# A change to a kernel

A Trainium2 kernel in raw Bass. Each change is traced through the code before it is run; then its result is given, and at the end why.

## The inputs

From the reference program:

~~~python
D_MODEL = 1024
BATCH = 1
SEQ = 256
DEPTH = 2
D_FF = 2816
HEAD_DIM_A = 64
N_HEADS_A = 8
N_KV_HEADS_A = 2
GROUP_A = N_HEADS_A // N_KV_HEADS_A
WINDOW = 128
BLOCK = 128
N_HEADS_B = 8
Q_LORA_RANK = 256
KV_LORA_RANK = 128
QK_NOPE_DIM = 64
QK_ROPE_DIM = 32
QK_DIM_B = QK_NOPE_DIM + QK_ROPE_DIM
V_DIM_B = 64
ROPE_BASE = 10000.0
WIDTH_A = N_HEADS_A * HEAD_DIM_A
WIDTH_B = N_HEADS_B * V_DIM_B
IN_SPLITS = (WIDTH_A, N_KV_HEADS_A * HEAD_DIM_A, N_KV_HEADS_A * HEAD_DIM_A,
             Q_LORA_RANK, KV_LORA_RANK, QK_ROPE_DIM, D_MODEL, D_MODEL)
IN_WIDTH = sum(IN_SPLITS)
IN_OFFSETS = tuple(int(o) for o in np.cumsum(IN_SPLITS)[:-1])
EPS = 1e-6
NEG = -1e30
kernel_name = "hybrid_swa_sink_mla_gated_macaron"
_drawn_inputs = setup_inputs
def setup_inputs(seed: int = 0) -> dict:
    key = jax.random.key(seed)
    ks = iter(jax.random.split(key, 32))
    L = DEPTH
    def w(shape, fan_in):
        return jax.random.normal(next(ks), shape, jnp.float32) * fan_in ** -0.5
    def gain(shape):
        return 1.0 + 0.02 * jax.random.normal(next(ks), shape, jnp.float32)
    x = jax.random.normal(next(ks), (BATCH, SEQ, D_MODEL), jnp.float32)
    start = jax.random.randint(next(ks), (BATCH, 1), 0, 4096, dtype=jnp.int32)
    positions = start + jnp.arange(SEQ, dtype=jnp.int32)[None, :]
    return {
        "x": x,
        "positions": positions,
        "ffn1_norm": gain((L, D_MODEL)),
        "ffn1_w_gate": w((L, D_MODEL, D_FF), D_MODEL),
        "ffn1_w_up": w((L, D_MODEL, D_FF), D_MODEL),
        "ffn1_w_down": w((L, D_FF, D_MODEL), D_FF),
        "mix_norm": gain((L, D_MODEL)),
        "w_in": w((L, D_MODEL, IN_WIDTH), D_MODEL),
        "swa_q_norm": gain((L, HEAD_DIM_A)),
        "swa_k_norm": gain((L, HEAD_DIM_A)),
        "swa_sinks": 0.5 * jax.random.normal(next(ks), (L, N_HEADS_A), jnp.float32),
        "mla_q_lora_norm": gain((L, Q_LORA_RANK)),
        "mla_w_uq": w((L, Q_LORA_RANK, N_HEADS_B * QK_DIM_B), Q_LORA_RANK),
        "mla_kv_lora_norm": gain((L, KV_LORA_RANK)),
        "mla_w_ukv": w((L, KV_LORA_RANK, N_HEADS_B * (QK_NOPE_DIM + V_DIM_B)), KV_LORA_RANK),
        "mla_q_norm": gain((L, QK_DIM_B)),
        "mla_k_norm": gain((L, QK_DIM_B)),
        "w_branch_a": w((L, WIDTH_A, D_MODEL), WIDTH_A),
        "w_branch_b": w((L, WIDTH_B, D_MODEL), WIDTH_B),
        "w_out": w((L, D_MODEL, D_MODEL), D_MODEL),
        "ffn2_norm": gain((L, D_MODEL)),
        "ffn2_w_gate": w((L, D_MODEL, D_FF), D_MODEL),
        "ffn2_w_up": w((L, D_MODEL, D_FF), D_MODEL),
        "ffn2_w_down": w((L, D_FF, D_MODEL), D_FF),
    }
def setup_inputs(seed=0):
    import zlib
    import numpy as np
    out = dict(_drawn_inputs(seed))
    spreads = {}
    factors = {'ffn1_norm': 4.458,
     'mix_norm': 6.258,
     'swa_q_norm': 8.0,
     'swa_k_norm': 8.0,
     'swa_sinks': 22.968,
     'mla_q_lora_norm': 8.0,
     'mla_kv_lora_norm': 8.0,
     'mla_q_norm': 8.0,
     'mla_k_norm': 8.0,
     'ffn2_norm': 5.159}
    for name, (base, spread) in spreads.items():
        noise = np.random.default_rng([zlib.crc32(name.encode()), seed]).standard_normal(out[name].shape)
        drawn = base * np.exp(spread * noise) if base else spread * noise
        out[name] = __import__('jax').numpy.asarray(drawn.astype(out[name].dtype))
    for name, factor in factors.items():
        out[name] = (out[name] * factor).astype(out[name].dtype)
    return out
~~~

## The kernel

This version passes the check below. Parts that the changes do not touch are left out, as marked.

~~~python
from contextlib import ExitStack
import numpy as np
import concourse.bass as bass
from concourse import mybir
F32 = mybir.dt.float32
F32R = mybir.dt.float32r
I32 = mybir.dt.int32
ALU = mybir.AluOpType
ACT = mybir.ActivationFunctionType
AX = mybir.AxisListType.X
P = 128
D_MODEL, SEQ, DEPTH, D_FF = 1024, 256, 2, 2816
TT = SEQ // P
KC = D_MODEL // P
HALF = 512
HA, DA, GA = 8, 64, 4
HB, NOPE, ROPE, VB = 8, 64, 32, 64
QKB = NOPE + ROPE
# ... lines 19 to 21 left out
SCALE_A = DA ** -0.5
SCALE_B = float(np.float32(QKB ** -0.5))
# ... lines 24 to 28 left out
UQ_COLS = HB * QKB
UKV_COLS = HB * (NOPE + VB)
# ... lines 31 to 34 left out
UKV, UQ, GATE4, BRANCH, OUT = KC + 4, KC + 5, KC + 7, KC + 11, KC + 15
MIX_SLOTS = 3
MIX_COLS = {"proj": PROJ_COLS, "gate": GU_COLS, "uq": UQ_COLS, "ukv": UKV_COLS, "branch": GU_COLS, "out": GU_COLS}
MIX0 = FB
FFN2_0 = FB + len(MIX)
BLOCKS = 2 * FB + len(MIX)
def at_block(kind, j):
# ... lines 42 to 48 stand in the diff
TWO_PI = 2 * np.pi
TWO_PI_PARTS = (6.28125, float(np.float32(TWO_PI - 6.28125) // 2 ** -20 * 2 ** -20), 0.0)
TWO_PI_PARTS = TWO_PI_PARTS[:2] + (float(np.float32(TWO_PI - TWO_PI_PARTS[0] - TWO_PI_PARTS[1])),)
HALF_PI = float(np.float32(np.pi / 2))
PI_IN = 3.1415925
ROUND = 1.5 * 2.0 ** 23
TAB_STEPS = 7 + 2 * 11
V_STEPS = 29
SEGS = 3
class Signal:
    def __init__(self, sem, per_layer, first=0):
        self.sem, self.per_layer, self.first = sem, per_layer, first
    def at(self, layer, k):
        return layer * self.per_layer + (k + 1 + self.first)
def build(nc, x_in, pos_in, cols_in, rows_in, w_ffn, w_proj, w_gate, w_uq, w_ukv, w_branch, w_out,
          masks_in, freq_in, out):
    with ExitStack() as ctx:
# ... lines 66 to 88 left out
        sq = sb("sq", [P, TT * HB * QKB])
# ... lines 90 to 92 left out
        qkB_PT = sb("qkB_PT", [P, 2 * TT * HB * QKB])
        qB = qkB_PT[:, 0:TT * HB * QKB].rearrange("p (t n) -> p t n", t=TT)
        kB = qkB_PT[:, TT * HB * QKB:].rearrange("p (t n) -> p t n", t=TT)
        PT = qkB_PT[:, :].rearrange("p (h n) -> p h n", h=HB)
        qTB = sb("qTB", [QKB, HB, SEQ])
        kTB = sb("kTB", [QKB, HB, SEQ])
        S = sb("S", [P, HB, SEGS * P])
        folded = S[:, :, :].rearrange("p h n -> p (h n)")[:, 4 * HALF:6 * HALF].rearrange("p (b s n) -> p b s n", b=2, s=2)
        O = sq[:, 0:TT * HB * VB].rearrange("p (t n) -> p t n", t=TT)
        oTh = sb("oTh", [P, 8, SEQ], F32R)
        oTl = sb("oTl", [P, 8, SEQ], F32R)
        SG = sb("SG", [P, KC, 2 * SEQ])
        ident = sb("ident", [P, P])
# ... lines 106 to 114 left out
        cols = sb("cols", [P, 7 + 3 * KC])
# ... lines 116 to 135 left out
        esink, rden2 = sb("esink", [P, 16]), sb("rden2", [P, 2, 16])
# ... lines 137 to 140 left out
        ps = ctx.enter_context(nc.psum_tensor("ps", [P, 8, HALF], F32))
# ... lines 142 to 158 left out
        gz_done = signal("gz_done", KC)
# ... lines 160 to 205 left out
        q_rot = signal("q_rot", 1)
# ... lines 207 to 209 left out
        k_norm = signal("k_norm", 1)
        v_copied = signal("v_copied", 2)
        b_ps = signal("b_ps", 8)
        bq_T = signal("bq_T", 4)
        bk_T = signal("bk_T", 4)
# ... lines 215 to 222 left out
        pt_act = signal("pt_act", HB)
# ... lines 224 to 227 left out
        o_ps = signal("o_ps", 2 * TT)
        o_done = signal("o_done", 2 * TT)
        ot_ps = signal("ot_ps", 4)
# ... lines 231 to 238 left out
        def start_cols(i):
            c = (i % 2) * KC * P + (i // 2) * HALF
            return slice(c, c + HALF)
        block = ctx.enter_context(nc.Block())
        @block.sync
        def _(sp):
            sp.dma_start(ident[:, :], masks_in[0, :, 0:P]).then_inc(ident_in.sem, 16)
            x_tokens = x_in.rearrange("b (t p) d -> p (b t) d", p=P)
            def load_x(h):
                part = slice(h * HALF, (h + 1) * HALF)
                sp.dma_start(x[:, :, part], x_tokens[:, :, part]).then_inc(x_in_done[h].sem, 16)
# ... lines 250 to 258 left out
            for s, sem in enumerate((start_in[3].sem, raw_gu_in[1].sem)):
                part = slice(s * KC * P, (s + 1) * KC * P)
                sp.dma_start(raw_gu[1][:, part], w_ffn[1, :, part]).then_inc(sem, 16)
            def load_mix(l, k):
                kind, j = MIX[k]
                src = {"proj": w_proj, "gate": w_gate, "uq": w_uq, "ukv": w_ukv,
# ... lines 265 to 268 left out
                elif k == 2:
# ... lines 270 to 272 left out
                sp.dma_start(mix_raw[k % MIX_SLOTS][:, 0:MIX_COLS[kind]], src[l * count + j])\
                  .then_inc(mix_in[k % MIX_SLOTS].sem, 16)
            def load_small(l):
                sp.dma_start(cols[:, :], cols_in[l]).then_inc(small_in.sem, 16)
                sp.dma_start(rows[:, :], rows_in[l:l + 1, :].to_broadcast([P, 2 * ROPE + HA])).then_inc(rows_in_done.sem, 16)
# ... lines 278 to 281 left out
            def load_ffn_first(l, w):
                for b in range(2):
                    if w == 1:
                        sp.wait_ge(lo_gu.sem, lo_gu.at(l, MIX0 + OUT + 1 + b))
                    elif l > 0:
# ... lines 287 to 318 left out
            for i in range(2 * TT):
                t, half = i % 2, slice(i // 2 * HALF, (i // 2 + 1) * HALF)
                sp.wait_ge(x_done.sem, x_done.at(DEPTH - 1, 4 * TT + i))
                sp.dma_start(out[0, t * P:(t + 1) * P, half], x[:, t, half]).then_inc(out_done.sem, 16)
# ... lines 323 to 326 left out
        def _(pool):
# ... lines 328 to 340 left out
            def inverse_rms(l, n):
# ... lines 342 to 351 left out
                for t in range(TT):
                    pool.tensor_scalar(diag[:, t, :], ident[:, :], rs[:, t:t + 1], None, ALU.mult).then_inc(diag_done.sem, 1)
# ... lines 354 to 359 left out
            pool.dma_start(posk_i[:, :], pos_in.to_broadcast([P, SEQ])).then_inc(table_in.sem, 16)
# ... lines 361 to 365 left out
            for t, (a, b) in enumerate(((0, P), (P, SEGS * P))):
# ... lines 367 to 371 left out
            for q, shift in ((0, 0.25), (1, 0.0)):
# ... lines 373 to 376 left out
                for i, part in enumerate(TWO_PI_PARTS):
                    then(pool.tensor_scalar(ang[:, 6, :], ang[:, 3, :], -part, None, ALU.mult))
# ... lines 379 to 393 left out
        def _(act):
            act.dma_start(cols[:, :], cols_in[0]).then_inc(small_in.sem, 16)
            act.dma_start(rows[:, :], rows_in[0:1, :].to_broadcast([P, 2 * ROPE + HA])).then_inc(rows_in_done.sem, 16)
# ... lines 397 to 399 left out
            for l in range(DEPTH):
                def split_mix(k):
                    m, ncols = k % MIX_SLOTS, MIX_COLS[MIX[k][0]]
                    act.wait_ge(mix_in[m].sem, l * mix_in[m].per_layer + 16 * (k // MIX_SLOTS + 1))
                    if k < 2:
                        act.wait_ge(gu_used.sem, gu_used.at(l, MIX0 + k - 2))
                    elif k == 2:
                        act.wait_ge(d_used.sem, d_used.at(l, FB - 1))
                    else:
                        act.wait_ge(gu_used.sem, gu_used.at(l, MIX0 + k - MIX_SLOTS))
                    act.activation(mix_hi[m][:, 0:ncols], mix_raw[m][:, 0:ncols], ACT.Copy).then_inc(hi_gu.sem, 1)
                def split_gu(n, i2, e):
# ... lines 412 to 415 left out
                    elif n % 2:
                        act.wait_ge(gu_used.sem, gu_used.at(n // 2, MIX0 + OUT + 1 + e))
                    elif n > 0:
                        act.wait_ge(gu_used.sem, gu_used.at(n // 2 - 1, FFN2_0 + FB - 2 + e))
                    act.activation(wh_gu[b], raw_gu[b], ACT.Copy).then_inc(hi_gu.sem, 1)
                def start_high(i):
                    act.wait_ge(start_in[i].sem if i < 3 else raw_gu_in[0].sem, 16)
                    act.activation(wh_gu[0][:, start_cols(i)], raw_gu[0][:, start_cols(i)], ACT.Copy)\
                       .then_inc(start_hi.sem if i < 3 else hi_gu.sem, 1)
                def split_d(n, i2, e):
# ... lines 426 to 431 left out
                    act.activation(wh_d[b], raw_d[b], ACT.Copy).then_inc(hi_d.sem, 1)
                def gate_low(n, i2, e):
                    b = e % 2
                    act.wait_ge(gate_ps.sem, i2 + (n * FB + e + 1))
                    act.activation(folded[:, b, 0, :], ps[:, 2 * b, SEQ:2 * SEQ], ACT.Copy).then_inc(g_low.sem, 1)
# ... lines 437 to 440 left out
                def up_low(n, i2, e):
                    b = e % 2
                    act.wait_ge(gu_used.sem, i2 + gu_used.at(n // 2, (0, FFN2_0)[n % 2] + e))
                    act.activation(folded[:, b, 1, :], ps[:, 2 * b + 1, SEQ:2 * SEQ], ACT.Copy).then_inc(u_low.sem, 1)
                def prod_high(n, i2, e):
                    b = e % 2
                    act.wait_ge(prod_done.sem, i2 + (n * FB + e + 1))
                    act.activation(aTh[:, b, :], prod[:, b, :], ACT.Copy).then_inc(a_hi.sem, 1)
# ... lines 449 to 453 left out
                def columns_high(n, h, quarter=None):
                    act.wait_ge(small_in.sem, small_in.per_layer * (l + 1))
                    for c in range(4 * h, 4 * h + 4) if quarter is None else range(4 * h + 2 * quarter, 4 * h + 2 * quarter + 2):
                        if c % 2 == 0:
                            act.wait_ge(ht_ps.sem, ht_ps.at(l, 4 * n + c // 2))
                        ins = act.activation(hTh[:, c, :], ps[:, X_BANK[c // 2], (c % 2) * SEQ:(c % 2 + 1) * SEQ], ACT.Copy,
                                             scale=cols[:, 7 + n * KC + c:8 + n * KC + c])
# ... lines 461 to 469 left out
                def spread_rs(n):
                    act.wait_ge(rsb_ps.sem, rsb_ps.at(l, n))
                    act.activation(rsB[:, :], ps[:, RS_BANK[n], 0:SEQ], ACT.Copy).then_inc(rsb_done.sem, 1)
# ... lines 473 to 507 left out
                if l == 0:
# ... lines 509 to 518 left out
                    for s, (landed, sig) in enumerate(((start_in[3], start_hi), (raw_gu_in[1], hi_gu))):
                        part = slice(s * KC * P, (s + 1) * KC * P)
                        act.wait_ge(landed.sem, 16)
                        act.activation(wh_gu[1][:, part], raw_gu[1][:, part], ACT.Copy).then_inc(sig.sem, 1)
                ffn(0, lambda: split_mix(0))
                split_mix(1)
                norm(1)
                for k in range(2, GATE1 + 1):
                    split_mix(k)
# ... lines 528 to 533 left out
                split_mix(GATE1 + 1)
                act.wait_ge(rs_done.sem, rs_done.at(l, 2 * RS_STEPS - 1))
                act.wait_ge(gu_used.sem, gu_used.at(l, at_block("proj", KC - 1)))
                for t in range(TT):
                    act.activation(proj[:, t, HALF:2 * HALF], ps[:, 5 + 2 * t, :], ACT.Copy, scale=rs[:, t:t + 1])\
                       .then_inc(proj_act.sem, 1)
                for t in range(TT):
                    act.activation(proj[:, t, 0:HALF], ps[:, 4 + 2 * t, :], ACT.Copy, scale=rs[:, t:t + 1])\
                       .then_inc(proj_act.sem, 1)
                def gate_tanh(j):
                    act.wait_ge(gz_done.sem, gz_done.at(l, j))
                    act.activation(SG[:, j, :], SG[:, j, :], ACT.Tanh, scale=0.5).then_inc(tanh_done.sem, 1)
                gate_tanh(0)
                split_mix(GATE1 + 2)
                gate_tanh(1)
                split_mix(UKV)
                for c in range(3):
                    if c != 1:
                        act.wait_ge(c_ps.sem, c_ps.at(l, c // 2))
                    src = ps[:, 3, c * SEQ:(c + 1) * SEQ] if c < 2 else ps[:, 1, 0:SEQ]
                    ins = act.activation(oTh[:, c, :], src, ACT.Copy, scale=cols[:, c:c + 1])
                    if c != 0:
                        ins.then_inc(c_hi.sem, 1)
                split_mix(UQ)
                gate_tanh(2)
                split_mix(UQ + 1)
                act.wait_ge(a_ps.sem, a_ps.at(l, 0))
                for c in range(2):
                    act.activation(qTA[:, 2 * c:2 * c + 2, :].rearrange("p c n -> p (c n)"), ps[:, 4 + c, :], ACT.Copy,
                                   scale=cols[:, 3:4]).then_inc(a_T.sem, 1)
                act.activation(kTA[:, :], ps[:, 6, 0:SEQ], ACT.Copy, scale=cols[:, 4:5]).then_inc(a_T.sem, 1)
                gate_tanh(3)
                act.wait_ge(gu_used.sem, gu_used.at(l, at_block("ukv", 0)))
                act.activation(vB[:, 0, :], ps[:, 3, :], ACT.Copy).then_inc(v_copied.sem, 1)
                act.activation(vB[:, 1, :], ps[:, 2, :], ACT.Copy).then_inc(v_copied.sem, 1)
                act.activation(sq[:, 0:2 * HALF].rearrange("p (b n) -> p b n", b=2), ps[:, 0:2, :], ACT.Square)\
# ... lines 570 to 580 stand in the diff
                        for t, (a, b) in enumerate(((0, P), (P, SEGS * P))):
                            ins = act.activation(S[:, h, a:b], S[:, h, a:b], ACT.Exp, bias=ntop[:, 2 * h + t:2 * h + t + 1],
                                                 scale=(SCALE_A, SCALE_B)[br], accum_out=den[:, 2 * h + t:2 * h + t + 1])
                        ins.then_inc(p_done.sem, 1)
                def copy_pt(br):
                    for h in range(4 * br, 4 * br + 4):
                        act.wait_ge(pt_ps.sem, pt_ps.at(l, br * HB + h))
                        act.activation(PT[:, h, :], ps[:, 4 + h % 4, 0:SEGS * P], ACT.Copy).then_inc(pt_act.sem, 1)
                def o_high(br):
                    for c in range(2):
                        act.wait_ge(ot_ps.sem, ot_ps.at(l, 2 * br + c))
# ... lines 592 to 608 stand in the diff
                split_mix(BRANCH + 1)
                o_high(0)
                split_mix(BRANCH + 2)
                exps(1, range(HB))
                copy_pt(1)
                split_mix(BRANCH + 3)
                o_high(1)
                split_mix(OUT)
                for p, following in enumerate((OUT + 1, None, OUT + 2, OUT + 3)):
                    act.wait_ge(merged.sem, merged.at(l, p))
                    act.activation(hTh[:, 2 * p:2 * p + 2, :], merge[:, p % 2, :, :], ACT.Copy)\
                       .then_inc(m_hi.sem, 1)
                    if following is not None:
                        split_mix(following)
# ... lines 623 to 631 left out
        def _(dve):
            dve.wait_ge(ident_in.sem, 16)
            for l in range(DEPTH):
                def split_mix(k):
                    m, ncols = k % MIX_SLOTS, MIX_COLS[MIX[k][0]]
                    dve.wait_ge(hi_gu.sem, hi_gu.at(l, MIX0 + k))
                    dve.tensor_tensor(mix_lo[m][:, 0:ncols], mix_raw[m][:, 0:ncols], mix_hi[m][:, 0:ncols].bitcast(F32),
                                      ALU.subtract).then_inc(lo_gu.sem, 1)
# ... lines 640 to 643 left out
                def split_second(n):
                    for half, sig in enumerate((lo_first, lo_gu)):
                        if n == 0 and half == 0:
# ... lines 647 to 649 left out
                        part = slice(half * KC * P, (half + 1) * KC * P)
                        dve.tensor_tensor(wl_gu[1][:, part], raw_gu[1][:, part], wh_gu[1][:, part].bitcast(F32), ALU.subtract)\
# ... lines 652 to 660 left out
                def start_square(h):
                    part = x[:, 1, h * HALF:(h + 1) * HALF]
                    dve.wait_ge(x_done.sem, x_done.at(0, h * TT + 1 - 2 * TT))
                    dve.scalar_tensor_tensor(out=sq[:, h * HALF:(h + 1) * HALF], in0=part, scalar=1.0, in1=part, op0=ALU.mult,
# ... lines 665 to 690 left out
                def residual(n):
                    for h in range(2):
                        for t in range(TT):
# ... lines 694 to 696 left out
                            elif n == 1:
# ... lines 698 to 700 left out
                            part = x[:, t, h * HALF:(h + 1) * HALF]
                            factor = 0.5 if n == 1 else half_rs[:, t:t + 1]
                            dve.scalar_tensor_tensor(out=part, in0=ps[:, 4 + 2 * t + h, :], scalar=factor, in1=part,
                                                     op0=ALU.mult, op1=ALU.add).then_inc(x_done.sem, 1)
                def columns_low(n, part=range(KC)):
                    dve.wait_ge(small_in.sem, small_in.per_layer * (l + 1))
                    for c in part:
                        if c % 2 == 0:
                            dve.wait_ge(ht_hi.sem, ht_hi.at(l, 4 * n + c // 2))
                        ins = dve.scalar_tensor_tensor(out=hTl[:, c, :], in0=ps[:, X_BANK[c // 2], (c % 2) * SEQ:(c % 2 + 1) * SEQ],
                                                 scalar=cols[:, 7 + n * KC + c:8 + n * KC + c],
# ... lines 712 to 756 left out
                ffn(0, lambda: split_mix(0))
# ... lines 758 to 763 left out
                def gate_scale(j):
                    dve.wait_ge(gu_used.sem, gu_used.at(l, at_block("gate", j)))
                    dve.tensor_tensor(SG[:, j, :].rearrange("p (g n) -> p g n", g=2),
                                      ps[:, GATE_BANK[j], :].rearrange("p (g n) -> p g n", g=2),
                                      rsB[:, :].unsqueeze(1).to_broadcast([P, 2, SEQ]), ALU.mult).then_inc(gz_done.sem, 1)
                columns_low(1)
                for k in range(1, GATE1 + 1):
                    split_mix(k)
                dve.wait_ge(rsb_done.sem, rsb_done.at(l, 1))
                gate_scale(0)
                split_mix(GATE1 + 1)
# ... lines 775 to 796 left out
                gate_scale(1)
                dve.wait_ge(c_rs.sem, c_rs.at(l, 0))
                for a, b, r in ((CQ0, CKV0, 0), (CKV0, KR0, 2)):
                    part = proj[:, :, a:b]
                    ins = dve.tensor_tensor(part, part, rsC[:, r:r + 2].unsqueeze(2).to_broadcast([P, TT, b - a]), ALU.mult)
                ins.then_inc(c_norm.sem, 1)
                split_mix(GATE1 + 2)
                dve.wait_ge(a_rs.sem, a_rs.at(l, 0))
                dve.tensor_tensor(qk, qk, rsA.rearrange("p (t h) -> p t h", t=TT).unsqueeze(3)
                                  .to_broadcast([P, TT, 10, DA]), ALU.mult).then_inc(a_norm.sem, 1)
                gate_scale(2)
                for c in range(3):
                    if c != 1:
                        dve.wait_ge(c_hi.sem, c_hi.at(l, c // 2))
                    src = ps[:, 3, c * SEQ:(c + 1) * SEQ] if c < 2 else ps[:, 1, 0:SEQ]
                    ins = dve.scalar_tensor_tensor(out=oTl[:, c, :], in0=src, scalar=cols[:, c:c + 1],
# ... lines 813 to 815 left out
                split_mix(UKV)
                split_mix(UQ)
                dve.wait_ge(rows_in_done.sem, rows_in_done.per_layer * (l + 1))
                dve.wait_ge(trig_done.sem, trig_done.at(l, 0))
                for q in range(2):
                    low, high = (rows[:, q * ROPE + i:q * ROPE + i + 16].unsqueeze(1).to_broadcast([P, TT, 16])
# ... lines 822 to 828 left out
                gate_scale(3)
                split_mix(UQ + 1)
# ... lines 831 to 837 left out
                def scores(br, heads):
                    for h in heads:
                        dve.wait_ge(s_ps.sem, s_ps.at(l, br * HB + h))
                        src = ps[:, 4 + h % 4, 0:SEGS * P]
                        if br == 0:
                            slope = 2.0 ** (-8.0 * (h + 1) / HA) / SCALE_A
                            ins = dve.scalar_tensor_tensor(out=S[:, h, :], in0=negdist[:, :], scalar=slope, in1=src,
                                                           op0=ALU.mult, op1=ALU.add)
                        else:
                            ins = dve.tensor_tensor(S[:, h, :], src, maskB[:, :], ALU.add)
                        ins.then_inc(s_sb.sem, 1)
                def tops(br, half):
                    g = HB // 2
                    heads, cells = slice(half * g, (half + 1) * g), slice(half * g * TT, (half + 1) * g * TT)
                    dve.wait_ge(s_sb.sem, s_sb.at(l, br * HB + heads.stop - 1))
                    m = mx[:, heads.start * SEGS:heads.stop * SEGS]
                    then(dve.tensor_reduce(m, S[:, heads, :].rearrange("p h (s k) -> p (h s) k", k=P), AX, ALU.max))
                    m3 = m.rearrange("p (h s) -> p h s", s=SEGS)
                    t2 = top[:, cells].rearrange("p (h t) -> p h t", t=TT)
                    if br == 0:
                        dve.tensor_tensor(t2[:, :, 0], m3[:, :, 0], sink8[:, heads], ALU.max)
                        then(dve.tensor_tensor(m3[:, :, 1], m3[:, :, 1], sink8[:, heads], ALU.max))
                    else:
                        then(dve.tensor_copy(t2[:, :, 0], m3[:, :, 0]))
                    then(dve.tensor_tensor(t2[:, :, 1], m3[:, :, 1], m3[:, :, 2], ALU.max))
                    ins = dve.tensor_scalar(ntop[:, cells], top[:, cells], -(SCALE_A, SCALE_B)[br], None, ALU.mult)
                    if br == 0:
                        then(ins)
                        ins = dve.tensor_tensor(sinkx[:, cells].rearrange("p (h t) -> p h t", t=TT),
                                                ntop[:, cells].rearrange("p (h t) -> p h t", t=TT),
                                                rows[:, 2 * ROPE + heads.start:2 * ROPE + heads.stop].unsqueeze(2)
                                                .to_broadcast([P, g, TT]), ALU.add)
# ... lines 870 to 895 stand in the diff
                    dve.tensor_tensor(rot[0][:, t], qh[:, t, :, NOPE:], cg[:, 0, t, :].unsqueeze(1).to_broadcast([P, HB, ROPE]),
                                      ALU.mult)
                    dve.tensor_tensor(rot[1][:, t, :, 0:16], qh[:, t, :, NOPE + 16:],
                                      sg[:, 0, t, 0:16].unsqueeze(1).to_broadcast([P, HB, 16]), ALU.mult)
                    ins = dve.tensor_tensor(rot[1][:, t, :, 16:32], qh[:, t, :, NOPE:NOPE + 16],
# ... lines 901 to 906 stand in the diff
                dve.tensor_tensor(kh[:, :, :, 0:NOPE], ps[:, 0:2, :].rearrange("p t (h d) -> p t h d", d=NOPE),
# ... lines 908 to 915 stand in the diff
                    if br == 0:
                        dve.wait_ge(sink_out.sem, sink_out.at(l, 0))
                        then(dve.tensor_tensor(den, den, esink[:, :], ALU.add))
                    dve.reciprocal(rden2[:, br, :], den).then_inc(rden_done.sem, 1)
                def copy_pt(br):
                    for h in range(4 - 4 * br, HB - 4 * br):
                        dve.wait_ge(pt_ps.sem, pt_ps.at(l, br * HB + h))
# ... lines 923 to 934 stand in the diff
                        dve.wait_ge(ot_hi.sem, ot_hi.at(l, 2 * br + c))
                        part = slice(4 * br + 2 * c, 4 * br + 2 * c + 2)
                        dve.tensor_tensor(oTl[:, part, :].rearrange("p c n -> p (c n)"), ps[:, 4 * br + c, :],
                                          oTh[:, part, :].rearrange("p c n -> p (c n)").bitcast(F32),
                                          ALU.subtract).then_inc(ot_lo.sem, 1)
                def branch_ready(br, p):
                    if p % 2 == 0:
                        dve.wait_ge(br_ps.sem, br_ps.at(l, br * 2 + p // 2))
                    else:
                        dve.wait_ge(gu_used.sem, gu_used.at(l, MIX0 + BRANCH + br * 2 + p // 2))
                def gate_a(p):
                    branch_ready(0, p)
                    dve.wait_ge(tanh_done.sem, tanh_done.at(l, 2 * p + 1))
                    part = SG[:, 2 * p:2 * p + 2, 0:SEQ]
                    dve.scalar_tensor_tensor(out=part, in0=part, scalar=1.0, in1=ps[:, p, :].rearrange("p (c n) -> p c n", c=2),
                                             op0=ALU.add, op1=ALU.mult).then_inc(gated_a.sem, 1)
                def merge_b(p):
                    branch_ready(1, p)
                    m2 = merge[:, p % 2, :, :]
                    dve.scalar_tensor_tensor(out=m2, in0=SG[:, 2 * p:2 * p + 2, SEQ:], scalar=1.0,
                                             in1=ps[:, p, :].rearrange("p (c n) -> p c n", c=2),
                                             op0=ALU.add, op1=ALU.mult).then_inc(gated_b.sem, 1)
                    dve.wait_ge(gated_b.sem, gated_b.at(l, p))
                    dve.tensor_tensor(m2, m2, SG[:, 2 * p:2 * p + 2, 0:SEQ], ALU.add).then_inc(merged.sem, 1)
# ... lines 959 to 968 stand in the diff
                gate_scale(7)
                copy_pt(0)
                split_mix(BRANCH + 1)
                o_scale(0)
                scores(1, range(4))
                o_low(0)
                tops(1, 0)
                scores(1, range(4, HB))
                tops(1, 1)
                gate_a(0)
                gate_a(1)
# ... lines 980 to 987 stand in the diff
                split_mix(OUT)
                merge_b(0)
                merge_b(1)
                split_mix(OUT + 1)
                merge_b(2)
                merge_b(3)
                split_mix(OUT + 2)
                split_mix(OUT + 3)
# ... lines 996 to 1005 left out
        def _(pe):
            def mm(dst, w, m, start, stop):
                return pe.matmul(dst, w, m, start=start, stop=stop, skip_group_check=True)
            def weight_by_act(dst, wh, wl, mh, ml, start, stop):
                mm(dst, wh, mh, start, False)
                mm(dst, wh, ml, False, False)
                return mm(dst, wl, mh, False, stop)
            def act_by_weight(dst, ah, al, wh, wl, start, stop):
                mm(dst, ah, wh, start, False)
                mm(dst, ah, wl, False, False)
                return mm(dst, al, wh, False, stop)
            def keep_warm(n):
                for _ in range(n):
                    pe.matmul(ps[:, 2, 0:P], ident[:, :], ident[:, :], start=True, stop=True, skip_group_check=True)
# ... lines 1020 to 1022 left out
            for l in range(DEPTH):
                def columns(n):
                    for h in range(2):
                        pe.wait_ge(x_done.sem, x_done.at(l, 4 * n + (h + 1) * TT - 1 - 2 * TT))
                        for c in range(4 * h, 4 * h + 4):
                            for t in range(TT):
                                ins = pe.transpose(ps[:, X_BANK[c // 2], (c % 2) * SEQ + t * P:(c % 2) * SEQ + (t + 1) * P],
                                                   x[:, t, c * P:(c + 1) * P], ident[:, :])
# ... lines 1031 to 1038 left out
                def two_halves(dst, hi, lo, n):
                    for k in range(KC):
                        if k % 2 == 0:
                            pe.wait_ge(ht_lo.sem, ht_lo.at(l, 4 * n + k // 2))
                        for s in range(2):
                            c = (s * KC + k) * P
                            ins = weight_by_act(dst[:, s * SEQ:(s + 1) * SEQ], hi[:, c:c + P], lo[:, c:c + P],
                                                hTh[:, k, :], hTl[:, k, :], k == 0 and s == 0, k == KC - 1)
                    return ins
                def high(bank, hi, k, first):
                    mm(ps[:, bank, :], hi, hT[:, k, :, :].rearrange("p s n -> p (s n)"), first, False)
                def low(bank, lo, k, last):
                    return mm(ps[:, bank, 0:SEQ], lo, hTh[:, k, :], False, last)
                def gate_up(w, i2, e):
                    b = e % 2
                    pe.wait_ge(lo_gu.sem, i2 + lo_gu.at(l, (0, FFN2_0)[w] + e))
                    for s, sig in enumerate((gate_ps, gu_used)):
# ... lines 1056 to 1062 left out
                def gate_up_first(w):
# ... lines 1064 to 1066 left out
                    for k0 in range(0, KC, 2):
                        pe.wait_ge(ht_lo.sem, ht_lo.at(l, 8 * w + k0 // 2))
                        for s, sig in enumerate((gate_ps, gu_used)):
# ... lines 1070 to 1078 left out
                def gate_up_start():
                    for half in range(2):
                        for s, sig in enumerate((gate_ps, gu_used)):
                            piece = 2 * half + s
# ... lines 1083 to 1086 left out
                            for k0 in range(4 * half, 4 * half + 4, 2):
# ... lines 1088 to 1094 left out
                            if half == 1:
                                ins.then_inc(sig.sem, 1)
                def gate_up_second(w):
                    pe.wait_ge(lo_first.sem, lo_first.at(l, w))
                    for s, sig in enumerate((gate_ps, gu_used)):
# ... lines 1100 to 1136 left out
                for k in range(KC):
# ... lines 1138 to 1140 left out
                    for t in range(TT):
                        for g, (a, b) in enumerate(((0, 512), (512, 1024), (1024, PROJ_COLS))):
                            dst = ps[:, 4 + 2 * t + g, :] if g < 2 else ps[:, 1, t * (b - a):(t + 1) * (b - a)]
                            ins = act_by_weight(dst, hTh[:, k, t * P:(t + 1) * P], hTl[:, k, t * P:(t + 1) * P],
# ... lines 1145 to 1147 left out
                def gates(j):
                    hi, lo = block_ready(at_block("gate", j))
                    if j in (2, 3, 6, 7):
                        pe.wait_ge(gz_done.sem, gz_done.at(l, j - 2))
                    elif j in (4, 5):
# ... lines 1153 to 1163 left out
                for c in range(3):
                    for t in range(TT):
                        dst = ps[:, 3, c * SEQ + t * P:c * SEQ + (t + 1) * P] if c < 2 else ps[:, 1, t * P:(t + 1) * P]
                        ins = pe.transpose(dst, proj[:, t, CQ0 + c * P:CQ0 + (c + 1) * P], ident[:, :])
# ... lines 1168 to 1171 left out
                for c in range(5):
                    for t in range(TT):
                        ins = pe.transpose(ps[:, 4 + c // 2, (c % 2) * SEQ + t * P:(c % 2) * SEQ + (t + 1) * P],
                                           proj[:, t, c * P:(c + 1) * P], ident[:, :])
                ins.then_inc(a_ps.sem, 1)
                def scores(br, heads):
                    for h in heads:
                        if h >= 4:
                            pe.wait_ge(s_sb.sem, s_sb.at(l, br * HB + h - 4))
                        elif br == 0:
# ... lines 1182 to 1187 stand in the diff
                        else:
                            q, k = qTB[:, h, :], kTB[:, h, :]
                        mm(ps[:, 4 + h % 4, 0:P], q[:, 0:P], k[:, 0:P], True, True)
                        mm(ps[:, 4 + h % 4, P:SEGS * P], q[:, P:SEQ], k, True, True).then_inc(s_ps.sem, 1)
                hi, lo = block_ready(at_block("ukv", 0))
                pe.wait_ge(c_lo.sem, c_lo.at(l, 1))
                for t in range(TT):
                    for h, bank in enumerate(((0, 3), (1, 2))[t]):
                        if bank == 0:
                            pe.wait_ge(gz_done.sem, gz_done.at(l, 2))
                        elif bank == 2:
                            pe.wait_ge(gz_done.sem, gz_done.at(l, 3))
                        ins = act_by_weight(ps[:, bank, :], oTh[:, 2, t * P:(t + 1) * P], oTl[:, 2, t * P:(t + 1) * P],
# ... lines 1201 to 1204 left out
                half = HB * QKB // 2
                for c in range(2):
                    hi, lo = block_ready(at_block("uq", c))
                    for t in range(TT):
                        for h in range(2):
                            if c == 0:
                                pe.wait_ge(s_sb.sem, s_sb.at(l, 4 + 2 * t + h))
                            ins = act_by_weight(ps[:, 4 + 2 * t + h, 0:half], oTh[:, c, t * P:(t + 1) * P],
                                                oTl[:, c, t * P:(t + 1) * P], hi[:, h * half:(h + 1) * half],
                                                lo[:, h * half:(h + 1) * half], c == 0, c == 1)
                    ins.then_inc(gu_used.sem, 1)
                gates(4)
                gates(5)
                def transpose_p(br):
                    for h in range(HB):
                        pe.wait_ge(p_done.sem, p_done.at(l, br * HB + h))
# ... lines 1221 to 1235 stand in the diff
                            dst = ps[:, t, h * VB:(h + 1) * VB]
                            for i, seg in enumerate(((0,), (1, 2))[t]):
                                if br == 0:
                                    val = proj[:, i, V0 + DA * (h // GA):V0 + DA * (h // GA + 1)]
# ... lines 1240 to 1270 stand in the diff
                        for c in range(4):
                            a = (((p % 2) * 2 + j) * 4 + c) * P
                            ins = weight_by_act(ps[:, p, j * SEQ:(j + 1) * SEQ], hi[:, a:a + P], lo[:, a:a + P],
# ... lines 1274 to 1284 stand in the diff
                branches(0, 1)
                pe.wait_ge(gz_done.sem, gz_done.at(l, 7))
# ... lines 1287 to 1295 stand in the diff
                branches(1, 1)
                pe.wait_ge(gated_a.sem, gated_a.at(l, 3))
                branches(1, 2)
                branches(1, 3)
                for j in range(4):
                    hi, lo = block_ready(MIX0 + OUT + j)
# ... lines 1302 to 1313 left out
def kernel(**inputs):
# ... lines 1315 to 1318 left out
    def tiles(w, cols):
        n = w.shape[2] // cols
        return w.reshape(L, w.shape[1] // P, P, n, cols).transpose(0, 3, 2, 1, 4)
    def ffn_blocks(name):
        gate, up = (tiles(a[f"{name}_w_{part}"], P).reshape(L, FB, P, KC * P) for part in ("gate", "up"))
# ... lines 1324 to 1331 left out
    ukv = a["mla_w_ukv"].reshape(L, KVRANK, HB, NOPE + VB)
# ... lines 1333 to 1341 left out
    nope = lambda g: np.concatenate([g[:, :NOPE], ones, np.zeros((L, P - QKB), f32)], axis=1)
# ... lines 1343 to 1368 left out
~~~

## The check

Each version is built for the chip and then run in the instruction-level simulator with its race detector on. The run must end, and the outputs must be finite and agree with the reference within bounds. A version can fail by a data race, a semaphore race, a deadlock, NaN or inf, wrong values, a read of memory that it has not written, or a refusal by the build. The simulator fills memory that was never written with NaN and refuses most reads of bytes that still belong to an earlier tile.

## Change 1, to the kernel above

~~~diff
--- before.py
+++ after.py
@@ -42,7 +42,7 @@
     return MIX0 + MIX.index((kind, j))
 assert FB % 2 == 0 and len(MIX) % MIX_SLOTS == 0
 GATE_BANK = (0, 2, 0, 2, 3, 2, 3, 2)
-LATENT_BANK = (4, 5, 6, 7, 0, 1, 3, 4)
+Q_BANK, K_BANK, K_ORDER = (4, 5, 6, 7), (0, 1, 3, 7), (3, 0, 1, 2)
 X_BANK = (2, 3, 4, 6)
 RS_BANK = (5, 3, 5)
 RS_STEPS = 4
@@ -570,11 +570,12 @@
                    .then_inc(k_sq.sem, 1)
                 split_mix(GATE4)
                 load_table(ACT.Exp)
+                split_mix(GATE4 + 1)
                 act.wait_ge(gu_used.sem, gu_used.at(l, at_block("uq", 1)))
                 act.wait_ge(k_var.sem, k_var.at(l, 0))
                 act.activation(sq[:, :].rearrange("p (b n) -> p b n", b=4), ps[:, 4:8, 0:HB * QKB // 2], ACT.Square)\
                    .then_inc(q_sq.sem, 1)
-                split_mix(GATE4 + 1)
+                split_mix(GATE4 + 2)
                 def exps(br, heads):
                     for h in heads:
                         act.wait_ge(top_done.sem, top_done.at(l, 2 * br + h // 4))
@@ -592,17 +593,16 @@
                         act.activation(oTh[:, 4 * br + 2 * c:4 * br + 2 * c + 2, :].rearrange("p c n -> p (c n)"),
                                        ps[:, 4 * br + c, :], ACT.Copy).then_inc(ot_hi.sem, 1)
                 exps(0, range(4))
-                split_mix(GATE4 + 2)
                 gate_tanh(4)
+                split_mix(GATE4 + 3)
+                gate_tanh(5)
+                for f in range(4):
+                    act.wait_ge(b_ps.sem, b_ps.at(l, f))
+                    act.activation(qTB[:, 2 * f:2 * f + 2, :].rearrange("p h n -> p (h n)"), ps[0:QKB, Q_BANK[f], :],
+                                   ACT.Copy, scale=cols[0:QKB, 5:6]).then_inc(bq_T.sem, 1)
                 exps(0, range(4, HB))
                 act.activation(esink[:, :], sinkx, ACT.Exp).then_inc(sink_out.sem, 1)
-                split_mix(GATE4 + 3)
-                gate_tanh(5)
                 gate_tanh(6)
-                for f in range(4):
-                    act.wait_ge(b_ps.sem, b_ps.at(l, f))
-                    act.activation(qTB[:, 2 * f:2 * f + 2, :].rearrange("p h n -> p (h n)"), ps[0:QKB, LATENT_BANK[f], :],
-                                   ACT.Copy, scale=cols[0:QKB, 5:6]).then_inc(bq_T.sem, 1)
                 split_mix(BRANCH)
                 copy_pt(0)
                 gate_tanh(7)
@@ -870,26 +870,25 @@
                     ins.then_inc(top_done.sem, 1)
                 dve.wait_ge(tab.sem, TAB_STEPS)
                 scores(0, range(HB))
+                split_mix(GATE4)
                 dve.wait_ge(k_sq.sem, k_sq.at(l, 0))
                 then(dve.tensor_reduce(ssK, sq[:, 0:2 * HALF].rearrange("p (h d) -> p h d", d=NOPE), AX, ALU.add))
                 ssK2 = ssK.rearrange("p (t h) -> p t h", t=TT)
                 then(dve.tensor_tensor(ssK2, ssK2, ssR.unsqueeze(2).to_broadcast([P, TT, HB]), ALU.add))
                 dve.tensor_scalar(varK, ssK, 1.0 / QKB, EPS, ALU.mult, ALU.add).then_inc(k_var.sem, 1)
-                split_mix(GATE4)
-                tops(0, 0)
+                split_mix(GATE4 + 1)
                 dve.wait_ge(q_sq.sem, q_sq.at(l, 0))
                 dve.tensor_reduce(ssQ, sq[:, :].rearrange("p (h d) -> p h d", d=QKB), AX, ALU.add).then_inc(q_ss.sem, 1)
                 dve.wait_ge(q_ss.sem, q_ss.at(l, 0))
                 dve.tensor_scalar(varQ, ssQ, 1.0 / QKB, EPS, ALU.mult, ALU.add).then_inc(q_var.sem, 1)
-                split_mix(GATE4 + 1)
-                tops(0, 1)
+                tops(0, 0)
                 gate_scale(4)
+                split_mix(GATE4 + 2)
                 dve.wait_ge(q_rs.sem, q_rs.at(l, 0))
                 then(dve.tensor_tensor(qB.rearrange("p t (b h d) -> p (t b) h d", b=2, d=QKB),
                                        ps[:, 4:8, 0:HB * QKB // 2].rearrange("p b (h d) -> p b h d", d=QKB),
                                        rsQ.rearrange("p (b h) -> p b h", b=4).unsqueeze(3).to_broadcast([P, 4, 4, QKB]),
                                        ALU.mult))
-                split_mix(GATE4 + 2)
                 qh = qB.rearrange("p t (h d) -> p t h d", d=QKB)
                 rot = [sq[:, i * 512:(i + 1) * 512].rearrange("p (t h d) -> p t h d", t=TT, h=HB) for i in range(2)]
                 for t in range(TT):
@@ -901,6 +900,9 @@
                                             sg[:, 0, t, 16:32].unsqueeze(1).to_broadcast([P, HB, 16]), ALU.mult)
                 then(ins)
                 dve.tensor_tensor(qh[:, :, :, NOPE:], rot[0], rot[1], ALU.add).then_inc(q_rot.sem, 1)
+                gate_scale(5)
+                split_mix(GATE4 + 3)
+                tops(0, 1)
                 dve.wait_ge(k_rs.sem, k_rs.at(l, 0))
                 kh = kB.rearrange("p t (h d) -> p t h d", d=QKB)
                 rk = rsK.rearrange("p (t h) -> p t h", t=TT).unsqueeze(3)
@@ -908,8 +910,6 @@
                                   rk.to_broadcast([P, TT, HB, NOPE]), ALU.mult)
                 dve.tensor_tensor(kh[:, :, :, NOPE:], krr[:, :, :].unsqueeze(2).to_broadcast([P, TT, HB, ROPE]),
                                   rk.to_broadcast([P, TT, HB, ROPE]), ALU.mult).then_inc(k_norm.sem, 1)
-                split_mix(GATE4 + 3)
-                gate_scale(5)
                 gate_scale(6)
                 def row_sums(br):
                     dve.wait_ge(p_done.sem, p_done.at(l, br * HB + HB - 1))
@@ -923,12 +923,13 @@
                         dve.tensor_copy(PT[:, h, :], ps[:, 4 + h % 4, 0:SEGS * P]).then_inc(pt_dve.sem, 1)
                 def o_scale(br):
                     dve.wait_ge(rden_done.sem, rden_done.at(l, br))
-                    r2 = rden2[:, br, :].rearrange("p (h t) -> p h t", t=TT)
-                    for t in range(TT):
-                        dve.wait_ge(o_ps.sem, o_ps.at(l, 2 * br + t))
-                        dve.tensor_tensor(O[:, t, :].rearrange("p (h d) -> p h d", d=VB),
-                                          ps[:, t, :].rearrange("p (h d) -> p h d", d=VB),
-                                          r2[:, :, t].unsqueeze(2).to_broadcast([P, HB, VB]), ALU.mult)\
+                    r2 = rden2[:, br, :].rearrange("p (h t) -> p t h", t=TT)
+                    for half in range(2):
+                        heads, part = slice(4 * half, 4 * half + 4), slice(half * SEQ, (half + 1) * SEQ)
+                        dve.wait_ge(o_ps.sem, o_ps.at(l, 2 * br + half))
+                        dve.tensor_tensor(O[:, :, part].rearrange("p t (h d) -> p t h d", d=VB),
+                                          ps[:, 0:2, part].rearrange("p t (h d) -> p t h d", d=VB),
+                                          r2[:, :, heads].unsqueeze(3).to_broadcast([P, TT, 4, VB]), ALU.mult)\
                            .then_inc(o_done.sem, 1)
                 def o_low(br):
                     for c in range(2):
@@ -959,10 +960,10 @@
                     dve.wait_ge(m_hi.sem, m_hi.at(l, p))
                     dve.tensor_tensor(hTl[:, 2 * p:2 * p + 2, :], m2, hTh[:, 2 * p:2 * p + 2, :].bitcast(F32), ALU.subtract)\
                        .then_inc(m_lo.sem, 1)
-                for f in range(4):
-                    dve.wait_ge(b_ps.sem, b_ps.at(l, 4 + f))
+                for i, f in enumerate(K_ORDER):
+                    dve.wait_ge(b_ps.sem, b_ps.at(l, 4 + i))
                     dve.tensor_scalar(kTB[:, 2 * f:2 * f + 2, :].rearrange("p h n -> p (h n)"),
-                                      ps[0:QKB, LATENT_BANK[4 + f], :], cols[0:QKB, 6:7], None, ALU.mult)\
+                                      ps[0:QKB, K_BANK[f], :], cols[0:QKB, 6:7], None, ALU.mult)\
                        .then_inc(bk_T.sem, 1)
                 row_sums(0)
                 split_mix(BRANCH)
@@ -980,8 +981,8 @@
                 copy_pt(1)
                 split_mix(BRANCH + 2)
                 row_sums(1)
+                split_mix(BRANCH + 3)
                 o_scale(1)
-                split_mix(BRANCH + 3)
                 gate_a(2)
                 o_low(1)
                 gate_a(3)
@@ -1182,6 +1183,8 @@
                             pe.wait_ge(a_T.sem, a_T.at(l, 2))
                         else:
                             pe.wait_ge(*pt_copied(l, 0, h + 4))
+                            if h == 0:
+                                pe.wait_ge(bk_T.sem, bk_T.at(l, 3))
                         if br == 0:
                             r = slice(DA * (h // GA), DA * (h // GA + 1))
                             q, k = qTA[r, h % GA, :], kTA[r, :]
@@ -1221,15 +1224,15 @@
                         if h >= 4:
                             pe.wait_ge(*pt_copied(l, br, h - 4))
                         elif br == 0:
-                            if h == 0:
-                                pe.wait_ge(bk_T.sem, bk_T.at(l, 3))
+                            if h == 3:
+                                pe.wait_ge(bk_T.sem, bk_T.at(l, K_ORDER.index(3)))
                             pe.wait_ge(bq_T.sem, bq_T.at(l, h))
                         else:
                             pe.wait_ge(s_sb.sem, s_sb.at(l, HB + h + 4))
                         for s in range(SEGS):
                             ins = pe.transpose(ps[:, 4 + h % 4, s * P:(s + 1) * P], S[:, h, s * P:(s + 1) * P], ident[:, :])
                         ins.then_inc(pt_ps.sem, 1)
-                def values(br):
+                def values(br, between=None):
                     for h in range(HB):
                         pe.wait_ge(*pt_copied(l, br, h))
                         for t in range(TT):
@@ -1240,31 +1243,36 @@
                                 else:
                                     val = vB[:, i, h * VB:(h + 1) * VB]
                                 ins = mm(dst, PT[:, h, seg * P:(seg + 1) * P], val, i == 0, i == t)
-                            if h == HB - 1:
-                                ins.then_inc(o_ps.sem, 1)
-                def transpose_o(br):
-                    pe.wait_ge(o_done.sem, o_done.at(l, 2 * br + TT - 1))
-                    for t in range(TT):
-                        for c in range(4):
+                        if h % 4 == 3:
+                            ins.then_inc(o_ps.sem, 1)
+                        if h == between:
+                            transpose_o(br, 0)
+                def transpose_o(br, half):
+                    pe.wait_ge(o_done.sem, o_done.at(l, 2 * br + half))
+                    for c in (2 * half, 2 * half + 1):
+                        for t in range(TT):
                             ins = pe.transpose(ps[:, 4 * br + c // 2, (c % 2) * SEQ + t * P:(c % 2) * SEQ + (t + 1) * P],
                                                O[:, t, c * P:(c + 1) * P], ident[:, :])
-                            if t == TT - 1 and c % 2:
-                                ins.then_inc(ot_ps.sem, 1)
+                    ins.then_inc(ot_ps.sem, 1)
                 gates(6)
-                pe.wait_ge(q_rot.sem, q_rot.at(l, 0))
-                for f in range(8):
-                    if f == 4:
-                        pe.wait_ge(k_norm.sem, k_norm.at(l, 0))
-                    if f == 6:
-                        pe.wait_ge(gz_done.sem, gz_done.at(l, 6))
-                    if f == 7:
-                        pe.wait_ge(bq_T.sem, bq_T.at(l, 0))
-                    for h in (2 * (f % 4), 2 * (f % 4) + 1):
+                def transpose_group(src, bank, f):
+                    for h in (2 * f, 2 * f + 1):
                         for t in range(TT):
-                            src = (qB if f < 4 else kB)[:, t, h * QKB:(h + 1) * QKB]
-                            ins = pe.transpose(ps[0:QKB, LATENT_BANK[f], (h % 2) * SEQ + t * P:(h % 2) * SEQ + (t + 1) * P],
-                                               src, ident[:, :])
+                            ins = pe.transpose(ps[0:QKB, bank, (h % 2) * SEQ + t * P:(h % 2) * SEQ + (t + 1) * P],
+                                               src[:, t, h * QKB:(h + 1) * QKB], ident[:, :])
                     ins.then_inc(b_ps.sem, 1)
+                def transpose_q():
+                    pe.wait_ge(q_rot.sem, q_rot.at(l, 0))
+                    for f in range(4):
+                        transpose_group(qB, Q_BANK[f], f)
+                def transpose_k():
+                    pe.wait_ge(k_norm.sem, k_norm.at(l, 0))
+                    for f in K_ORDER:
+                        if K_BANK[f] == 7:
+                            pe.wait_ge(bq_T.sem, bq_T.at(l, 3))
+                        elif K_BANK[f] == 3:
+                            pe.wait_ge(gz_done.sem, gz_done.at(l, 6))
+                        transpose_group(kB, K_BANK[f], f)
                 def branches(br, p, parts=(0, 1)):
                     hi, lo = block_ready(MIX0 + BRANCH + 2 * br + p // 2)
                     for j in parts:
@@ -1274,11 +1282,14 @@
                                                 oTh[:, 4 * br + c, :], oTl[:, 4 * br + c, :], c == 0, c == 3)
                     if parts[-1] == 1:
                         ins.then_inc((br_ps, gu_used)[p % 2].sem, 1)
+                transpose_q()
                 gates(7)
+                transpose_k()
                 transpose_p(0)
                 values(0)
                 scores(1, range(4))
-                transpose_o(0)
+                transpose_o(0, 0)
+                transpose_o(0, 1)
                 scores(1, range(4, HB))
                 pe.wait_ge(ot_lo.sem, ot_lo.at(l, 1))
                 branches(0, 0)
@@ -1287,9 +1298,9 @@
                 branches(0, 2)
                 transpose_p(1)
                 pe.wait_ge(gated_a.sem, gated_a.at(l, 1))
-                values(1)
+                values(1, between=6)
                 branches(0, 3, (0,))
-                transpose_o(1)
+                transpose_o(1, 1)
                 branches(0, 3, (1,))
                 pe.wait_ge(ot_lo.sem, ot_lo.at(l, 3))
                 branches(1, 0)
~~~

### Trace

**Step 1. The hunks in order.**
1. `LATENT_BANK` becomes `Q_BANK` (4,5,6,7), `K_BANK` (0,1,3,7) and `K_ORDER` (3,0,1,2).
2. ACT: `split_mix(GATE4 + 1)` and `(GATE4 + 2)` move earlier.
3. ACT: the `qTB` evacuation (`b_ps`, `bq_T`) and `gate_tanh(5)` move ahead of `exps(0, range(4, HB))`.
4. DVE: the gate splits, `tops` and `gate_scale(4)` are reordered.
5. DVE: `gate_scale(5)`, `split_mix(GATE4 + 3)` and `tops(0, 1)` go before the `kB` normalisation.
6. DVE `o_scale` works per half of the heads: it reads `ps[:, 0:2, part]`, writes `O`, waits `o_ps`, increments `o_done`.
7. DVE: `kTB` is evacuated in `K_ORDER`.
8. DVE: `split_mix(BRANCH + 3)` goes before `o_scale(1)`.
9. PE: the `bk_T.at(l, 3)` wait moves from `transpose_p` to `scores(1)`. `transpose_p` waits on the first `bk_T` at h == 3.
10. PE: `values` signals `o_ps` after h = 3 and h = 7. `transpose_o` takes a half and waits on one `o_done`.
11. PE: Q and K transposes are split around `gates(7)`.
12. PE: `transpose_o(0, 0)`, `transpose_o(0, 1)`, and `values(1, between=6)`.

**Step 2. Do the moved gate splits deadlock?** ACT `split_mix(GATE4 + 1)` is k = KC+8 and waits for `gu_used` of KC+5, which is `uq` 0. PE runs `uq` 0 after `s_sb` 4..7, and DVE `scores(0, range(HB))` supplies those before anything that was moved. DVE's split of GATE4 needs only ACT's earlier copy. DVE posts `k_var` before its split of GATE4+1, and ACT's copy for that split comes before ACT waits on `k_var`, so no circle forms. ACT's GATE4+2 waits for `uq` 1, which ACT has already waited for. GATE4+3 waits for `gates(4)`, which needs the split of GATE4. All of these can proceed.

**Step 3. Q path.** PE `transpose_q` follows `gates(6)`, which needs `gz_done` 4 and the split of GATE4+2. DVE does both before `q_rot`. ACT then takes `b_ps` 0..3 before `exps(0, 4..7)`. DVE `gate_scale(5)` needs PE `gates(5)`, issued earlier. ACT `gate_tanh(5)` needs that scale, and DVE's split of GATE4+3 needs ACT's copy, which stands before `gate_tanh(5)`. Banks 4..7 were last read by the `qB` product, ahead of `q_rot` on DVE. This path closes.

**Step 4. K path up to the evacuation.** The order is f = 3 (bank 7), 0 (bank 0), 1 (bank 1), 2 (bank 3). Bank 7 waits for `bq_T.at(l, 3)`, the last Q read. Banks 0 and 1 are free after `k_norm`. Bank 3 waits for `gz_done` 6. DVE waits `b_ps.at(l, 4 + i)` and reads `K_BANK[f]` for the same f, so the count and the bank agree. `kTB` f = 3 lands with `bk_T` index 0, matching `K_ORDER.index(3)` = 0.

**Step 5. Who protects banks 0 and 1 from `values(0)`?** DVE reads bank 0 at i = 1 and bank 1 at i = 2 in the `kTB` loop. The old code waited for `bk_T.at(l, 3)` at h == 0 of `transpose_p(0)`. Now PE has waited only for `bk_T` index 0 when it reaches `values(0)`, whose h = 0 writes `ps[:, 0, 0:64]` and `ps[:, 1, 0:64]`. Its other wait is `pt_copied(l, 0, 0)`. The definition is left out, but heads 0..3 of branch 0 are copied by ACT (`range(4 * br, 4 * br + 4)`). ACT up to that copy waits for `top_done`, `gz_done` 6, `b_ps` 0..3 and the mix signals, none posted by DVE after the bank 0 and 1 reads. `transpose_p` h = 4..7 waits for those same ACT copies. The full `bk_T` wait first appears in `scores(1)`, after `values(0)`. So the DVE reads of banks 0 and 1 and the PE writes are unordered, though in time the reads would probably finish first.

**Step 6. `o_scale(0)` against `transpose_o(0, 0)`.** PE finishes `values(0)`: bank t holds token tile t, and columns 0:256 are heads 0..3, 256:512 heads 4..7. DVE half 0 reads columns 0:256 of banks 0 and 1 and increments `o_done` to index 0. DVE half 1 then reads columns 256:512 of both banks and increments index 1.

PE, after `scores(1, range(4))`, runs `transpose_o(0, 0)` with one wait: `pe.wait_ge(o_done.sem, o_done.at(l, 2 * br + half))`, index 0. It then writes `ps[:, 4 * br + c // 2, (c % 2) * SEQ + t * P: ...]` for c = 0, 1:
- c = 0, t = 0: bank 0, columns 0:128.
- c = 0, t = 1: bank 0, columns 128:256.
- c = 1, t = 0: bank 0, columns 256:384.
- c = 1, t = 1: bank 0, columns 384:512.

The last two are exactly the bytes of heads 4..7 of token tile 0 that DVE half 1 still has to read. Could `scores(1)` in between order them? Its waits are `pt_copied(l, 0, h + 4)` and `bk_T.at(l, 3)`, all posted by DVE before `o_scale(0)`. They do not cover half 1. The old code waited for `o_done.at(l, 2 * br + TT - 1)`, both parts, before any transpose. Here PE is released the moment half 1 starts on DVE, so the conflict is close in time as well as unordered. Index 1 is waited for only by `transpose_o(0, 1)`, after the write. This is a finding on the same bytes.

**Step 7. `o_scale` against `values` in the same banks.** `o_ps` is now incremented after h = 3, and half 0 of DVE reads banks 0 and 1 while PE may write columns 256 onward of those banks for h = 4..7. In branch 1 the `between=6` placement aims for this overlap: only h = 7 follows the wait. The columns are disjoint, but the Trainium skill, page "PSUM — Partial Sum Buffer", says a TensorE write and a VectorE read on one bank and quadrant collide even at disjoint columns. All 128 partitions are in use, so nothing separates them. This is a second bank conflict.

**Step 8. Remaining places.** `transpose_o(1, 0)` writes bank 4 after h = 6, whose `pt_copied` waits cover the reads of P banks for heads 4..6. `transpose_o(1, 1)` writes bank 5, also covered. DVE half 0 of `o_scale(1)` needs the split of BRANCH+3, whose ACT copy follows `copy_pt(1)` and waits for block BRANCH, used by `branches(0, 1)` earlier. PE's wait inside `values(1)` can be met. The `r2` operand `p t h` unsqueezed to [P, TT, 4, VB] matches the output and input shapes. Each accumulation pair of `values` completes within its head before the next start flag in that bank, so clearing bits costs nothing.

**Step 9. Weighing.** No deadlock, shape fault or unwritten read was found. Three unordered pairs stand: `transpose_o(0, 0)` overwriting bank 0 columns 256:512 under the half 1 read (same bytes, released just as that read begins), `o_scale` reading banks 0 and 1 while `values` writes them, and `values(0)` against the `kTB` reads. The first holds on every schedule as a missing order. Wrong values could follow from it, but the race detector should report first. The forecast is a data race in layer 0 around `o_scale(0)` or just before it.

Verdict before the run: it fails with a data race (chance of passing: 4 in 100).

### Result

The version failed with a data race.

~~~text
PsumBankConflict: PSUM bank conflict (core 0): PE WRITE(ps) and the earlier DVE READ(ps) both use PSUM bank 0, partitions 0-31, and nothing orders them: the earlier instruction is DVE instruction #274 and engine PE is only synchronized with DVE instructions through #273.
Prior Instruction I-1884 : DVE TensorScalarPtr wait:S[b_ps]>=6 out=[dt.float32@kTB_set:[[2048, 96], [1, 512]]] in=[dt.float32@ps_set:[[4096, 96], [1, 512]], dt.float32@cols_set+6:[[31, 96], [1, 1]]] op0=AluOpType.mult reverse0=False op1=AluOpType.bypass reverse1=False apply_transpose=False is_tensor_scalar_addr=False is_scalar_tensor_tensor=False is_tensor_tensor_scan=False negate_second_output=False  update:S[bk_T]++1
Current Instruction I-3740 :  PE Matmult wait:S[pt_act]>=1 out=[dt.float32@ps_set:[[4096, 128], [1, 64]]] in=[dt.float32@proj_set+640:[[2368, 128], [1, 64]], dt.float32@qkB_PT_set:[[3072, 128], [1, 128]]] start_tensor_calc=True stop_tensor_calc=True tile_size=(128, 128) tile_position=(0, 0) 
~~~

## Trying a fix

Step 5 found it: DVE #274 (`b_ps` >= 6) reads bank 0 for `kTB` while `values(0)` writes columns 0:64. PE needs `bk_T` index 2 first. Steps 6 and 7 find the same slip in `o_scale`; giving each half of heads its own bank cures both.

~~~diff
--- before.py
+++ after.py
@@ -929,5 +929,5 @@
                         dve.wait_ge(o_ps.sem, o_ps.at(l, 2 * br + half))
                         dve.tensor_tensor(O[:, :, part].rearrange("p t (h d) -> p t h d", d=VB),
-                                          ps[:, 0:2, part].rearrange("p t (h d) -> p t h d", d=VB),
+                                          ps[:, half, :].rearrange("p (t h d) -> p t h d", t=TT, d=VB),
                                           r2[:, :, heads].unsqueeze(3).to_broadcast([P, TT, 4, VB]), ALU.mult)\
                            .then_inc(o_done.sem, 1)
@@ -1237,5 +1237,5 @@
                         pe.wait_ge(*pt_copied(l, br, h))
                         for t in range(TT):
-                            dst = ps[:, t, h * VB:(h + 1) * VB]
+                            dst = ps[:, h // 4, t * SEQ + (h % 4) * VB:t * SEQ + (h % 4 + 1) * VB]
                             for i, seg in enumerate(((0,), (1, 2))[t]):
                                 if br == 0:
@@ -1287,4 +1287,5 @@
                 transpose_k()
                 transpose_p(0)
+                pe.wait_ge(bk_T.sem, bk_T.at(l, K_ORDER.index(1)))
                 values(0)
                 scores(1, range(4))
~~~

The wait covers both `kTB` reads, and DVE reaches them without `values(0)`, so no circle forms. Heads 0..3 now fill bank 0 and heads 4..7 bank 1, so each `o_done` index frees exactly the bank its `transpose_o(0, half)` overwrites, and `values` leaves a bank before `o_scale` reads it. Each start flag still finds its bank's earlier sums complete. Remaining risks are an access-pattern slip and a hidden order fault from the moved hunks; passing is likely. Chance of passing: 84 in 100.

The patched version passed the check.

The run confirms that the three edits together pass; it does not test each edit alone, and the patched version was not run on a chip. The patch cures the fault and keeps the halves of `o_scale`. It gives up starting `values(0)` before the bank 1 read of the `kTB` loop. In the new layout index 1 would likely be enough there: bank 1 is first written at h = 4, behind `pt_copied(l, 0, 4)`, whose definition is left out.

## Why change 1 failed

The deciding rule is the message's: two engines on one bank and the same partitions need an order. Before the change, the wait for `bk_T.at(l, 3)` at h == 0 of `transpose_p(0)` gave it.

The Trainium skill's PSUM page agrees and adds a hardware error with mostly wrong reads if the accesses coincide. The matmul would also overwrite K data not yet evacuated. So a chip could be harmed whenever the timing lets them meet; how often is not run.

The trace in hindsight. The forecast was right, and step 5, which holds, decided it. Step 9 leans on step 6's `transpose_o(0, 0)` pair, but the step 5 pair comes earlier in PE order and was the one reported; the words "or just before it" cover it. Step 5's remark that the reads "would probably finish first" is a timing guess that no run settles.

The faults of steps 6 and 7 follow from the code but were not reported. The patched version lacks both. Steps 5, 6 and 8 rested partly on the left-out `pt_copied`; the message's `pt_act` >= 1 bears it out for head 0.

To carry over. When a full wait is replaced by a wait on its first increment and moved past other work, list every bank the remaining increments guard and find each one's next writer on the waiting engine. When work on PSUM is split into halves that two engines may touch at the same time, give each half its own banks or its own 32-partition quadrants, or keep an order between the two accesses.
